# A change to a kernel

A Trainium2 kernel in Tile. Each change is traced through the code before it is run; then its result is given, and at the end why.

## The inputs

From the reference program:

~~~python
D_MODEL = 1024
BATCH = 1
SEQ = 512
DEPTH = 2
GRID_W = 64
CTX_LEN = 256
HEAD_DIM = 64
H_ATT = 6
H_KV = 2
H_RET = 4
H_SSD = 6
SSD_GROUPS = 2
SSD_STATE = 128
SSD_CONV = 5
D_ATT = H_ATT * HEAD_DIM
D_KV = H_KV * HEAD_DIM
D_RET = H_RET * HEAD_DIM
D_SSD = H_SSD * HEAD_DIM
D_XBC = D_SSD + 2 * SSD_GROUPS * SSD_STATE
D_MIX = D_ATT + D_RET + D_SSD
D_FF = 4 * D_MODEL
IN_SPLITS = (D_ATT, D_KV, D_KV, D_RET, D_RET, D_RET, D_RET, D_SSD, D_XBC, 2 * H_SSD)
D_IN = sum(IN_SPLITS)
Q_BLOCK = 128
CHUNK = 128
ROPE_THETA = 10000.0
EPS = 1e-6
F32 = jnp.float32
kernel_name = 'hybrid_parallel_heads_dit_block'
_first_inputs = setup_inputs
_narrow_inputs = setup_inputs
~~~

The reference program's inputs, by name, type and shape:

~~~text
x: float32 [1, 512, 1024]
c: float32 [1, 1024]
ctx: float32 [1, 256, 1024]
c_ctx: float32 [1024]
w_mod: float32 [2, 1024, 6144]
b_mod: float32 [2, 6144]
norm_g: float32 [2, 4, 1024]
w_in: float32 [2, 1024, 2956]
w_out: float32 [2, 1024, 1024]
q_norm_g: float32 [2, 64]
k_norm_g: float32 [2, 64]
ret_decay_logit: float32 [2, 2, 4]
ret_gn_g: float32 [2, 256]
ret_gn_b: float32 [2, 256]
ssd_conv_w: float32 [2, 5, 896]
ssd_conv_b: float32 [2, 896]
ssd_dt_bias: float32 [2, 2, 6]
ssd_a_log: float32 [2, 2, 6]
ssd_d: float32 [2, 6]
ssd_norm_g: float32 [2, 384]
w_ff1: float32 [2, 1024, 4096]
w_ff2: float32 [2, 4096, 1024]
~~~

## The kernel

This version passes the check below. Parts that the changes do not touch are left out, as marked.

~~~python
from contextlib import ExitStack
import numpy as np
import concourse.bass as bass
import concourse.tile as tile
from concourse import mybir
from concourse._compat import with_exitstack
F32 = mybir.dt.float32
F32R = mybir.dt.float32r
F16 = mybir.dt.float16
I32 = mybir.dt.int32
BF16 = mybir.dt.bfloat16
AF = mybir.ActivationFunctionType
# ... lines 13 to 15 left out
DRAM = bass.MemoryType.DRAM
D = 1024
SEQ = 512
CTX = 256
TOK = SEQ + CTX
DEPTH = 2
KC = D // 128
FF = 4 * D
# ... lines 24 to 31 left out
def shape_constants():
# ... lines 33 to 37 left out
    half = 32
    inv = np.float32(THETA) ** (-np.arange(0, half, 2, dtype=np.float32) / np.float32(half))
# ... lines 40 to 57 left out
def run(gen, n=99):
    for _ in range(n):
        if next(gen, 0) == 0:
            break
@with_exitstack
def tile_hybrid_backbone(
# ... lines 64 to 73 left out
    w_out,
# ... lines 75 to 91 left out
):
    nc = tc.nc
    V, S, G, T = nc.vector, nc.scalar, nc.gpsimd, nc.tensor
    def dump(name, ap):
        if dbg is not None and name in dbg:
            nc.sync.dma_start(dbg[name], ap)
    cp = ctx.enter_context(tc.tile_pool(name="cp", bufs=1))
    sm = ctx.enter_context(tc.tile_pool(name="sm", bufs=2))
    wp = ctx.enter_context(tc.tile_pool(name="wp", bufs=1))
    pp = ctx.enter_context(tc.tile_pool(name="pp", bufs=2, space=PSUM))
    dp = ctx.enter_context(tc.tile_pool(name="dp", bufs=1, space=DRAM))
    def pA(shape, name):
        return pp.tile(shape, F32, tag="pa", name=name)
    def pB(shape, name):
        return pp.tile(shape, F32, tag="pb", name=name)
    def pC(shape, name):
        return pp.tile(shape, F32, tag="pc", name=name)
# ... lines 109 to 111 left out
    G.memset(sel, 0.0)
    G.memset(sel[:, 0:4:3], 1.0)
    ones = sel[:, 0:1]
    grp = {}
    for n in (2, 4):
        grp[n] = cp.tile([128, n], F32, name=f"grp{n}")
        G.memset(grp[n], 0.0)
        for g in range(n):
            G.memset(grp[n][g * 128 // n : (g + 1) * 128 // n, g : g + 1], 1.0)
    epsc = cp.tile([128, 1], F32, name="epsc")
    G.memset(epsc, EPS)
# ... lines 123 to 126 left out
    def rsqrt(y, xin, n, use):
# ... lines 128 to 133 left out
        for _ in range(3):
# ... lines 135 to 140 left out
    def rsqrt_mean(y, ssum, use, D=D, n=1):
        h = sm.tile([128, n], F32, tag=f"mh_{use}", name="rm_h", bufs=3 if n == 1 else 1)
        t = sm.tile([128, n], F32, tag=f"mt_{use}", name="rm_t", bufs=3 if n == 1 else 1)
        S.activation(t, ssum, AF.Sqrt, scale=1.0 / D, bias=epsc)
        V.tensor_scalar(h, ssum, -0.5 / D, -0.5 * EPS, ALU.mult, ALU.add)
# ... lines 146 to 168 left out
    def wraw(src, shape, name):
        r = wp.tile([128, 1024], F32, tag="wr", name=f"wr_{name}", bufs=3)
        v = r[:, : shape[1] * shape[2]].rearrange("p (a b) -> p a b", a=shape[1])
        for s_ap, c0, n0 in src:
            nc.sync.dma_start(v[:, :, c0 : c0 + n0], s_ap)
        return v
    def wunit(src, shape, name, lo_eng=None, pool=None):
        h = (pool or wp).tile([128, 2144 if pool is None else 2048], F32R, tag="wh", name=f"wh_{name}", bufs=2 if name[:2] == "o1" and pool else 1 if pool else 3)
        l = (pool or wp).tile([128, 2144 if pool is None else 2048], F32R, tag="wl", name=f"wl_{name}", bufs=2 if name[:2] == "o1" and pool else 1 if pool else 3)
        A, n = shape[1], shape[2]
        hv = h[:, : A * n].rearrange("p (a b) -> p a b", a=A)
        lv = l[:, : A * n].rearrange("p (a b) -> p a b", a=A)
        step = min(A, 1024 // n)
        for a0 in range(0, A, step):
            an = min(step, A - a0)
            r = wraw(src(a0, an), (128, an, n), f"{name}_{a0}")
            S.activation(hv[:, a0 : a0 + an], r, AF.Copy)
            (lo_eng or V).tensor_tensor(lv[:, a0 : a0 + an], r, hv[:, a0 : a0 + an].bitcast(F32), ALU.subtract)
        return hv, lv
    def wcols(w, k0, cols):
        return lambda a0, an: [(krows(w, k0 + a0, an, c, n), o, n) for c, o, n in cols]
    def krows(w, k0, kn, c0, cn):
        return w[k0 * 128 : (k0 + kn) * 128, c0 : c0 + cn].rearrange("(k p) n -> p k n", p=128)
# ... lines 192 to 194 left out
    cps = pC([128, 16], "cps")
# ... lines 196 to 198 left out
    S.activation(craw, cps, AF.Copy, scale=0.5)
    S.activation(cth, craw, AF.Tanh)
    csil = cp.tile([128, KC, 2], F32, name="csil")
    V.scalar_tensor_tensor(csil.rearrange("p k v -> p v k"), cth.rearrange("p (v k) -> p v k", v=2), 1.0,
                           craw.rearrange("p (v k) -> p v k", v=2), ALU.add, ALU.mult)
    chl = cp.tile([128, KC, 4], F32R, name="chl")
    V.tensor_copy(chl[:, :, 0:4:2], csil)
    V.tensor_tensor(chl[:, :, 1:4:2], csil, chl[:, :, 0:4:2].bitcast(F32), ALU.subtract)
    grow = [dp.tile([2, 2, D], F32, name=f"grow{l}") for l in range(DEPTH)]
    pcol = [cp.tile([128, R_END], F32, name=f"pcol{l}") for l in range(DEPTH)]
    abc = [cp.tile([128, 4, KC, 2], F32, name=f"abc{l}") for l in range(DEPTH)]
    def load_pcol(l):
# ... lines 211 to 220 left out
        q = pC([128, R_END], f"pps{l}")
        transpose(q, r)
        S.activation(pcol[l], q, AF.Copy)
        V.tensor_scalar(pcol[l][:, R_CW : R_CB + 7], pcol[l][:, R_CW : R_CB + 7], 0.5, None, ALU.mult)
    def mod_cols(l, sec, q, nrow):
# ... lines 226 to 229 left out
        else:
            o = pC([128, 4, nrow], f"mps{l}_{sec}")
            for k in range(4):
                transpose(o[:, k, :], q[:, k * 128 : (k + 1) * 128])
        t = sm.tile([128, 2, 4], F32, tag="mc_t", name=f"mc{l}_{sec}")
# ... lines 235 to 239 left out
        else:
            u = sm.tile([128, 4, 4], F32, tag="mc_u", name=f"mu{l}_{sec}")
            S.activation(u, o, AF.Copy)
# ... lines 243 to 251 left out
        else:
            V.tensor_tensor(t, t, bc(gcol, 1, 2), ALU.mult)
            o = pC([8, 128], f"gps{l}_{sec}")
            transpose(o, t.rearrange("p s k -> p (s k)"))
            r = sm.tile([R_END, 128], F32, tag="prow", name=f"grow{l}_{sec}", bufs=1)[:8]
            S.activation(r, o, AF.Copy)
# ... lines 258 to 260 left out
    def mod_exact(l, sec, raw, row):
        q = pB([2, 512], f"mq{l}_{sec}")
        for k in range(KC):
            v = raw(f"m{l}_{sec}_{k}")
            nc.sync.dma_start(v, w_mod[l, k * 128 : (k + 1) * 128, sec * 512 : (sec + 1) * 512])
            T.matmul(q, csil[:, k, :], v, start=k == 0, stop=k == KC - 1)
            yield
        r = row([2, 512], f"mr{l}_{sec}")
        S.activation(r, q, AF.Copy)
        mod_cols(l, sec, r, 2)
    def mod_whole(l, sec, row):
        q = pB([2, 512], f"mq{l}_{sec}")
        for u in range(4):
            r = wraw(wcols(w_mod[l], 0, [(sec * 512, 0, 512)])(2 * u, 2), (128, 2, 512), f"m{l}_{sec}_{u}")
            for k in range(2):
                T.matmul(q, csil[:, 2 * u + k, :], r[:, k], start=u + k == 0, stop=u + k == 4)
            if u == 3:
                r = row([2, 512], f"mr{l}_{sec}")
                S.activation(r, q, AF.Copy)
            yield
        mod_cols(l, sec, r, 2)
    def mod_split(l, sec, row):
        q = pB([4, 512], f"mq{l}_{sec}")
        for u in range(4):
            if u % 2 == 0:
                hu, lu = wunit(wcols(w_mod[l], 2 * u, [(sec * 512, 0, 512)]), (128, 4, 512), f"m{l}_{sec}_{u}", G)
            h, lo = hu[:, 2 * (u % 2) : 2 * (u % 2) + 2], lu[:, 2 * (u % 2) : 2 * (u % 2) + 2]
            for k in range(2):
                for w in (h, lo):
                    T.matmul(q, chl[:, 2 * u + k, :], w[:, k, :], start=(u == 0 and k == 0 and w is h),
                             stop=(u == 3 and k == 1 and w is lo))
            if u == 3:
                r = row([4, 512], f"mr{l}_{sec}")
                S.activation(r, q, AF.Copy)
            yield
        mod_cols(l, sec, r, 4)
    def mod_sums(l, sec, acc, raw=None):
        for k in range(KC):
            if raw:
                r = raw(f"m{l}_{sec}_{k}")
                nc.sync.dma_start(r, w_mod[l, k * 128 : (k + 1) * 128, sec * 512 : (sec + 1) * 512])
            else:
                if k % 2 == 0:
                    r2 = wraw(wcols(w_mod[l], 0, [(sec * 512, 0, 512)])(k, 2), (128, 2, 512), f"m{l}_{sec}_{k}")
# ... lines 305 to 311 left out
            yield
        yield
        q = pB([128, 4, 2], f"mq{l}_{sec}")
# ... lines 315 to 318 left out
    def cond_cols(n):
        m = 128 // n
        K = D // m
        r = sm.tile([R_END, 128], F32, tag="prow", name="crow_g", bufs=1)
        for s, src in enumerate((c[0], c_ctx)):
            for g in range(n):
                nc.sync.dma_start(r[s * K : (s + 1) * K, g * m : (g + 1) * m], src.rearrange("(k p) -> k p", p=m))
        q = pC([128, 2 * K], "cps_g")
# ... lines 327 to 329 left out
        S.activation(a, q, AF.Copy, scale=0.5)
# ... lines 331 to 333 left out
    def mod_groups(secs, acc, cs):
        n = len(secs)
        m = 128 // n
        for k in range(D // m):
            if k % 2 == 0:
                r2 = wp.tile([128, 1024], F32, tag="wr", name=f"wr_mg{secs[0][0]}_{secs[0][1]}_{k}", bufs=3).rearrange(
                    "p (a b) -> p a b", a=2)
                for g, (l, sec) in enumerate(secs):
# ... lines 342 to 349 left out
            yield
        yield
        q = pB([128, 2, 4, n], f"mq{secs[0][0]}_{secs[0][1]}")
# ... lines 353 to 355 left out
        r = sm.tile([128, 2, 4, n], F32, tag="mg_r", name=f"mg{secs[0][0]}_{secs[0][1]}", bufs=1)
        S.activation(r, q, AF.Copy)
        for g, (l, sec) in enumerate(secs):
            mod_cols(l, sec, r[:, :, :, g].rearrange("p s k -> p k s"), 2)
            yield
    def gate_row(pool, l, which, stream):
        g = pool.tile([128, D], F32, tag="gate", name=f"gr{l}{which}{stream}")
        nc.sync.dma_start(g, grow[l][which, stream].partition_broadcast(128))
        return g
    def norm_stat(src, junk, root=True):
        ss = sm.tile([128, 1], F32, tag="nss", name="nss", bufs=3)
        rs = sm.tile([128, 1], F32, tag="nrs", name="nrs", bufs=3)
        S.activation(junk, src, AF.Square, accum_out=ss)
# ... lines 369 to 371 left out
        V.tensor_scalar(ss, ss, 1.0 / D, EPS, ALU.mult, ALU.add)
        rsqrt(rs, ss, 1, "x")
        return rs
    def modulate(q, xv, tt, l, which, hT, lo_eng=None, ks=(0, KC), cut=KC // 2):
        st = 0 if tt < 4 else 1
        for k in range(*ks):
            A = abc[l][:, 2 * which, k, st : st + 1]
# ... lines 379 to 383 left out
        hi, lo = hT
        kk = slice(*ks)
        S.activation(hi[:, tt, kk], xv[:, kk], AF.Copy)
        (lo_eng or V).tensor_tensor(lo[:, tt, kk], xv[:, kk], hi[:, tt, kk].bitcast(F32), ALU.subtract)
    def norm_tile(src, xh, tt, l, which, hT, lo_eng=None, half_bank=None):
        rs = norm_stat(src, xh)
        S.activation(xh, src, AF.Copy, scale=rs)
        if half_bank:
            q = [half_bank([128, 4, 128], f"nps{j}") for j in range(2)]
            q = [q[k // 4][:, k % 4, :] for k in range(KC)]
        else:
            q = pA([128, KC, 128], "nps")
            q = [q[:, k, :] for k in range(KC)]
        for k in range(KC):
            transpose(q[k], xh[:, k * 128 : (k + 1) * 128])
        modulate(q, xh.rearrange("p (k t) -> p k t", k=KC), tt, l, which, hT, lo_eng)
    def mm3(o, a, b, first, last):
        T.matmul(o, a[0], b[0], start=first, stop=False)
        T.matmul(o, a[0], b[1], start=False, stop=False)
        T.matmul(o, a[1], b[0], start=False, stop=last)
    xmid = [dp.tile([TOK, D], F32, name=f"xmid{l}") for l in range(DEPTH)]
    xend = dp.tile([TOK, D], F32, name="xend")
    def rows(ap, tt):
        return ap[tt * 128 : (tt + 1) * 128, :]
    def x_in(l, tt):
        if l == 0:
            return rows(x[0], tt) if tt < 4 else rows(xctx[0], tt - 4)
        return rows(xend, tt)
    def tiles(pool, name, n=6):
        return (pool.tile([128, n, KC, 128], F32R, tag="bigh", name=f"{name}_h"),
                pool.tile([128, n, KC, 128], F32R, tag="bigl", name=f"{name}_l"))
    def big(pool, name, ntok=TOK):
        return (pool.tile([128, KC, ntok], F32R, tag="bigh", name=f"{name}_h"),
                pool.tile([128, KC, ntok], F32R, tag="bigl", name=f"{name}_l"))
    def kv_unit(l):
        return wunit(wcols(w_in[l], 0, [(KA, 0, 256), (DT0, 256, 12)]), (128, 8, 268), f"kv{l}")
    def xbc_unit(l, js, eng=None):
        n = 128 * len(js)
        return wunit(wcols(w_in[l], 0, [(XBC + js[0] * 128, 0, n)]), (128, 8, n), f"xbc{l}{js[0]}", eng)
    def mixers(l, mp, hT, alloc_mix, kvw=None):
        wc = l < DEPTH - 1
        NQ = 6 if wc else 4
# ... lines 426 to 428 left out
        n9 = lambda shape, name, dt=F32: mp.tile(shape, dt, tag="n9", name=f"{name}{l}", bufs=2)
# ... lines 430 to 440 left out
        qad = dp.tile([TOK, 384], F32, name=f"qad{l}")
        kad = dp.tile([TOK, 128], F32, name=f"kad{l}")
        vad = dp.tile([TOK, 128], F32, name=f"vad{l}")
        qrd = dp.tile([TOK, 256], F32, name=f"qrd{l}")
        krd = dp.tile([TOK, 256], F32, name=f"krd{l}")
        vrd = dp.tile([TOK, 256], F32, name=f"vrd{l}")
        sgd = dp.tile([TOK, 256], F32, name=f"sgd{l}")
        szd = dp.tile([TOK, 384], F32, name=f"szd{l}")
        ssdd = dp.tile([TOK, 384], F32, name=f"ssdd{l}")
        attd = dp.tile([384, TOK], F32, name=f"attd{l}")
# ... lines 451 to 453 left out
        hh, hl = hT
        def tm_group(name, n, cols, nt, consume, banks=(pB,), us=None):
            us = us or [wunit(wcols(w_in[l], 4 * u, cols), (128, 4, n), f"{name}{l}{u}", G if name == "qa" else None) for u in range(2)]
            for tt in range(nt):
                q = banks[tt % len(banks)]([128, 512], f"{name}p{l}{tt}")
                for k in range(KC):
                    u, i = divmod(k, KC // len(us))
                    mm3(q[:, :n], (hh[:, tt, k, :], hl[:, tt, k, :]), (us[u][0][:, i, :], us[u][1][:, i, :]), k == 0, k == KC - 1)
                consume(tt, q)
                yield
        def stage(n, name):
            return mp.tile([128, 512], F32, tag="st", name=f"st_{name}{l}", bufs=3)[:, :n]
        def rope(st, t, nh):
            t2 = s1([128, 384], "rp")[:, : nh * 64]
            sv = sinv[:, t].rearrange("p (x d) -> p x d", x=2)
            G.tensor_tensor(v4(t2)[:, :, :, 0:16], v4(st)[:, :, :, 16:32], bc(sv[:, :, 0:16], 1, nh), ALU.mult)
            G.tensor_tensor(v4(t2)[:, :, :, 16:32], v4(st)[:, :, :, 0:16], bc(sv[:, :, 16:32], 1, nh), ALU.mult)
            G.tensor_tensor(v3(st), v3(st), bc(cosv[:, t], 1, nh), ALU.mult)
            G.tensor_tensor(st, st, t2, ALU.add)
        def qk_norm(q, st, t, nh, goff, ms=None):
            n = nh * 64
            late = ms is not None
# ... lines 476 to 480 left out
            S.activation(st, q, AF.Copy)
            V.tensor_reduce(ms, v3(sq), AX.X, ALU.add)
            G.tensor_tensor(v3(st), v3(st), bc(par[:, goff : goff + 64], 1, nh), ALU.mult)
            if t < 4:
                rope(st, t, nh)
            if not late:
                V.tensor_scalar(ms, ms, 1.0 / 64, EPS, ALU.mult, ALU.add)
                rsqrt(rs, ms, nh, "qk")
                G.tensor_tensor(v3(st), v3(st), bc(rs, 2, 64), ALU.mult)
# ... lines 490 to 492 left out
        def c_kv(t, q):
            if t % 3 == 0 and l == 0:
                kvr[t // 3] = kvt[:, t : t + 3, :]
            elif t % 3 == 0:
                kvr[t // 3] = wp.tile([128, D], F32, tag="wr", name=f"kvr{l}{t}", bufs=3)[:, 0:768].rearrange(
                    "p (t c) -> p t c", t=3)
            S.activation(kvr[t // 3][:, t % 3, :], q[:, 0:256], AF.Copy)
            V.tensor_tensor(dtr[:, t, :], q[:, 256:268], par[:, P_DTB : P_DTB + 12], ALU.add)
        run(tm_group("kv", 268, [(KA, 0, 256), (DT0, 256, 12)], 6, c_kv, (pB, pC), kvw[:1]))
        if l:
            for i in range(2):
                G.tensor_copy(kvt[:, 3 * i : 3 * i + 3], kvr[i])
                kvr[i] = kvt[:, 3 * i : 3 * i + 3]
        def kv_post():
            for i in range(2):
                ts = slice(3 * i, 3 * i + 3)
# ... lines 509 to 517 left out
                for h in range(2):
                    k = kv[:, :, h, :]
                    G.tensor_tensor(k, k, bc(par[:, P_KG : P_KG + 64], 1, 3), ALU.mult)
                    G.tensor_tensor(k, k, bc(rs[:, :, h], 2, 64), ALU.mult)
# ... lines 522 to 524 left out
        def mod_secs(*secs):
            if l == 0:
                for s in secs:
                    yield from (mod_whole if s in (6,7,8,9,) else mod_split)(0, s, lambda shape, name: mp.tile([128, 512], F32, tag="fcol", name=name)[: shape[0]])
        def chain(*gens):
            for g in gens:
                yield from g
# ... lines 532 to 539 left out
        frow = u3([128, TOK], "frow", F32R)
        def decays():
# ... lines 542 to 546 left out
            G.memset(fcol, 0.0)
            q = pC([128, 3, 72], f"cum{l}")
# ... lines 549 to 552 left out
            for o in (0, 32):
                S.activation(fcol[:, :, o : o + 6], qc6[:, 0, :, 0:6], AF.Copy)
                S.activation(fcol[:, :, o + 6 : o + 12], qc6[:, 1, :, 6:12], AF.Copy)
# ... lines 556 to 561 left out
            G.memset(frow[64:128].bitcast(F32), 0.0)
            q = pA([64, TOK], f"frp{l}")
            for t in range(6):
                transpose(q[:, t * 128 : (t + 1) * 128], fcol[:, t, :])
            S.activation(frow[0:64], q, AF.Copy)
# ... lines 567 to 572 left out
        def conv_chunk(j):
            on = wc or j < 5
            h, lo = cwu[j]
# ... lines 576 to 578 left out
            G.memset(cin[:, 0:2], 0.0)
            G.memset(cin[:, 514:518], 0.0)
            if on:
                G.memset(cin[:, 774:776], 0.0)
            for c0, t0, t1 in ((2, 0, 512), (518, 512, 768))[: 2 if on else 1]:
                q = pB([128, 512], f"xbc{l}{j}{t0}")[:, : t1 - t0]
                qv = q.rearrange("p (t c) -> p t c", c=128)
                ts = slice(t0 // 128, t1 // 128)
                for k in range(KC):
                    mm3(qv, (h[:, k, :], lo[:, k, :]), (hh[:, ts, k, :], hl[:, ts, k, :]), k == 0, k == KC - 1)
                S.activation(cin[:, c0 : c0 + t1 - t0], q, AF.Copy)
# ... lines 590 to 602 left out
            if j < 5:
                q = pA([128, 6, 128], f"xt{l}{j}")
# ... lines 605 to 607 left out
                S.activation(o, q, AF.Copy)
        for js in ((3, 4), (5, 6), (0, 1), (2,)):
            h, lo = kvw[1] if js[0] == 3 and len(kvw) > 1 else xbc_unit(l, js)
            for i, j in enumerate(js):
                cwu[j] = (h[:, :, i * 128 : (i + 1) * 128], lo[:, :, i * 128 : (i + 1) * 128])
# ... lines 613 to 619 left out
        def ssd_mask(g):
            q = pA([128, 6, 128], f"G{l}{g}")
# ... lines 622 to 627 left out
        def ssd_head_a(h):
# ... lines 629 to 631 left out
            for d in range(2):
                r = 6 * d + h
                qf = pA([128, 6, 128], f"F{l}{h}{d}")
# ... lines 635 to 646 left out
            G.tensor_tensor(tb[:, :NQ], gf[:, 1, :NQ], bc(dtv[:, :NQ, 6 + h], 2, 128), ALU.mult)
            for t in range(NQ):
                V.scalar_tensor_tensor(tb[:, t, :], gf[:, 0, t, :], dtv[:, t, h : h + 1], tb[:, t, :], ALU.mult, ALU.add)
            G.tensor_tensor(tb[:, :NQ], tb[:, :NQ], a[:, :NQ], ALU.mult)
            mats[h] = tb
        def ssd_head_b(h):
            o = 64 * (h % 2)
            xc = slice((h // 2) * 128, (h // 2 + 1) * 128)
            for t0, t1 in ((0, 4), (4, 6))[: 2 if wc else 1]:
                q = pC([128, t1 - t0, 128], f"yi{l}{h}{t0}")
# ... lines 657 to 662 left out
        def ssd_state(i):
            for d in range(2):
                t = orders[d][i]
                st = sst[d]
                hs = slice(6 * d, 6 * d + 6)
# ... lines 668 to 671 left out
                if i > 0 and (wc or t < 4):
                    q = pC([128, 6, 64], f"in{l}{d}{i}")
# ... lines 674 to 680 left out
                if i < 5:
                    q = pC([128, 6, 64], f"ds{l}{d}{i}")
# ... lines 683 to 685 left out
                    if i == 0:
                        S.activation(st, q, AF.Copy)
# ... lines 688 to 693 left out
        G.memset(qss, 1.0)
        def c_qa(t, q):
            st = stage(384, f"qa{t}")
            qk_norm(q[:, 0:384], st, t, 6, P_QG, qss[:, t, :])
            nc.sync.dma_start(tv(qad)[:, t, :], st)
        def c_krv(t, q):
            st = stage(512, f"krv{t}")
            S.activation(st, q, AF.Copy)
# ... lines 702 to 705 left out
        def c_qg(t, q):
            st = stage(512, f"qg{t}")
            th = s1([128, 384], f"th{t}")[:, 0:256]
            S.activation(st[:, 0:256], q[:, 0:256], AF.Copy)
            S.activation(th, q[:, 256:512], AF.Tanh, scale=0.5)
            S.activation(st[:, 256:512], q[:, 256:512], AF.Copy, scale=0.5)
# ... lines 712 to 716 left out
        def c_z(t, q):
            st = stage(384, f"zt{t}")
            hz = s1([128, 384], f"zh{t}")
            S.activation(st, q[:, 0:384], AF.Tanh, scale=0.5)
            S.activation(hz, q[:, 0:384], AF.Copy, scale=0.5)
            V.scalar_tensor_tensor(st, st, 1.0, hz, ALU.add, ALU.mult)
            nc.sync.dma_start(tv(szd)[:, t, :], st)
        fill = chain(tm_group("qa", 384, [(QA, 0, 384)], NQ, c_qa), tm_group("z", 384, [(Z0, 0, 384)], NQ, c_z))
# ... lines 725 to 728 left out
        for h in range(6):
            run(fill, nf[2 * h])
            if h < 5:
                ssd_head_a(h + 1)
            run(fill, nf[2 * h + 1])
            ssd_state(h)
            if h == 0:
                for t in range(NQ):
                    (G, V)[t % 2].tensor_tensor(v3(y_tok[:, t]), v3(xs_tok[:, t]), bc(par[:, P_SD : P_SD + 6], 2, 64), ALU.mult)
            ssd_head_b(h)
        run(fill)
        ssq = sm.tile([128, 6], F32, tag="ssq", name=f"ssq{l}")
        rq = sm.tile([128, 6], F32, tag="rqs", name=f"rqs{l}")
        G.memset(ssq, 1.0)
        for t in range(NQ):
# ... lines 744 to 746 left out
            G.tensor_tensor(yv, yv, sz, ALU.mult)
# ... lines 748 to 750 left out
        for t in range(NQ):
            S.activation(y_tok[:, t, :], y_tok[:, t, :], AF.Copy, scale=rq[:, t : t + 1])
        nc.sync.dma_start(tv(ssdd, NQ), y_tok[:, :NQ, :])
        def dup_T(d, h, nt, nm):
# ... lines 755 to 757 left out
            q = pA([128, TOK], f"dT{nm}{l}")
# ... lines 759 to 761 left out
        def stack_k(d, h, nm):
            q = dup_T(d, h, 6, f"k{nm}")
            k1 = u3([128, TOK], f"k1{nm}", F32R)
            S.activation(k1, q, AF.Copy, scale=0.125)
            V.scalar_tensor_tensor(k1[64:128], q[64:128], 0.125, k1[64:128].bitcast(F32), ALU.mult, ALU.subtract)
            return k1
        def split_q(d, h, nm):
            q = dup_T(d, h, NQ, f"q{nm}")
            qh = u3([128, TOK], f"qh{nm}", F32R)
            ql = u3([128, TOK], f"ql{nm}", F32R)
            S.activation(qh[:, :NT], q, AF.Copy)
# ... lines 773 to 778 left out
        S.activation(vat[:, :, :, 0:64], vr4, AF.Copy)
# ... lines 780 to 788 left out
        def att_head(h):
# ... lines 790 to 795 left out
            main, other = (slice(64, 128), slice(0, 64)) if odd else (slice(0, 64), slice(64, 128))
            for tp in range(NQ // 2):
                k0, nk = (0, 6) if tp < 2 else (4, 2)
                PT = [m6([128, 2, 3, 256], f"PT{h}{tp}{i}", F32R) for i in range(2 if nk == 6 else 1)]
                for t in (2 * tp, 2 * tp + 1):
                    qc = slice(t * 128, (t + 1) * 128)
                    q = pA([128, nk * 128], f"s{l}{h}{t}")
# ... lines 803 to 813 left out
                    if t % 2:
                        S.activation(pf, pf, AF.Copy, scale=den[:, t : t + 1])
                    else:
                        V.tensor_scalar(pf, pf, den[:, t : t + 1], None, ALU.mult)
                    dc = slice((t % 2) * 128, (t % 2 + 1) * 128)
                    for i in range(len(PT)):
                        n = min(nk, 3)
                        q2 = pC([128, n, 128], f"pt{l}{h}{t}{i}")
                        for kt in range(n):
                            transpose(q2[:, kt, :], p[:, 3 * i + kt, :])
                        S.activation(PT[i][:, 0, :n, dc], q2, AF.Copy)
                        V.tensor_tensor(PT[i][:, 1, :n, dc], q2, PT[i][:, 0, :n, dc].bitcast(F32), ALU.subtract)
                o = pC([128, 256], f"pv{l}{h}{tp}")
# ... lines 827 to 831 left out
                S.activation(f, o[other], AF.Copy)
                V.tensor_tensor(f, f, o[main], ALU.add)
                nc.sync.dma_start(attd[h * 64 : (h + 1) * 64, tp * 256 : (tp + 1) * 256], f)
                yield
# ... lines 836 to 846 left out
        S.activation(g128, lgc, AF.Exp, scale=128.0)
# ... lines 848 to 859 left out
        def ret_prep(h):
# ... lines 861 to 866 left out
            G.tensor_tensor(kw, dup[0], bc(bc(kwt[:, h], 1, 6), 3, 64), ALU.mult)
            ps = []
            for dd, nm in zip(dup, "kq"):
                q = pA([128, TOK], f"dT{nm}r{h}{l}")
                for t in range(NQ):
                    transpose(q[:, t * 128 : (t + 1) * 128], dd[:, t].rearrange("p a b -> p (a b)"))
                ps.append(q)
            kT, qT = (u3([128, TOK], f"{nm}T{h}")[0:64] for nm in "kq")
            q2 = u3([128, TOK], f"q2{h}")
            S.activation(kT[:, :NT], ps[0][0:64, :NT], AF.Copy, scale=0.125)
            S.activation(qT[:, :NT], ps[1][0:64, :NT], AF.Copy)
# ... lines 878 to 881 left out
        def ret_head(h):
# ... lines 883 to 890 left out
            for t0, t1 in ((0, 4), (4, 6))[: 2 if wc else 1]:
                q = pC([128, t1 - t0, 128], f"rs{l}{h}{t0}")
                for t in range(t0, t1):
                    ts = slice(t * 128, (t + 1) * 128)
                    T.matmul(q[:, t - t0], kT[:, ts], qT[:, ts], start=True, stop=True)
                V.tensor_tensor(R[:, t0:t1], q, bc(W[:, 0:128], 1, t1 - t0), ALU.mult)
            ds = pC([128, 6, 64], f"rd{l}{h}")
            for t in range(6):
                T.matmul(ds[:, t], kw[:, t].rearrange("p a b -> p (a b)"), v[:, t], start=True, stop=True)
            yield
            st = mp.tile([128, 6, 64], F32, tag=f"S{h % 2}", name=f"rst{l}{h}")
            for d, t in ((0, 4), (1, 5))[: 2 if wc else 0]:
                G.memset(st[64 * d : 64 * d + 64, t], 0.0)
            for i in range(5):
                for d in range(2):
                    hp = slice(64 * d, 64 * d + 64)
# ... lines 907 to 911 left out
            yield
            y = pB([128, 6, 64], f"ry{l}{h}")
            for t in range(NQ):
                T.matmul(y[:, t], R[:, t], v[:, t], start=True, stop=False)
                T.matmul(y[:, t], q2[:, t * 128 : (t + 1) * 128], st[:, t], start=False, stop=True)
                if t % 2:
                    yield
            sq = t3([128, 6, 64], f"dsq{h}")[:, :NQ]
            var = sm.tile([128, 6], F32, tag="var", name=f"var{l}{h}")[:, :NQ]
            rs = sm.tile([128, 6], F32, tag="grs", name=f"grs{l}{h}")[:, :NQ]
            S.activation(sq, y[:, :NQ], AF.Square)
            V.tensor_reduce(var, sq, AX.X, ALU.add)
            if True and h == 3:
                rsqrt_mean(rs, var, "gn", 64, NQ)
            else:
                V.tensor_scalar(var, var, 1.0 / 64, EPS, ALU.mult, ALU.add)
                rsqrt(rs, var, NQ, "gn")
            d = ry[pr][:, :NQ, h % 2, :]
            V.tensor_tensor(d, y[:, :NQ], bc(rs, 2, 64), ALU.mult)
            V.tensor_tensor(d, d, gs[h][0], ALU.mult)
            V.tensor_tensor(d, d, gs[h][1], ALU.add)
            if h % 2:
                put_tok(3 + pr, ry[pr].rearrange("p t h d -> p t (h d)")[:, :NQ])
        def ret_gain(h):
            hs = slice(h * 64, (h + 1) * 64)
            gb = s1([128, 2, 64], f"gb{h}")
            for i, ap in enumerate((ret_gn_g[l], ret_gn_b[l])):
                nc.sync.dma_start(gb[:, i], ap[hs].partition_broadcast(128))
            a, b = (ryt[h % 2][:, c : c + 384].rearrange("p (t d) -> p t d", d=64)[:, :NQ] for c in (768, 1152))
            nc.sync.dma_start(a, tv(sgd, NQ)[:, :, hs])
            G.tensor_tensor(b, a, bc(gb[:, 1], 1, NQ), ALU.mult)
            G.tensor_tensor(a, a, bc(gb[:, 0], 1, NQ), ALU.mult)
            gs[h] = (a, b)
        def centre_v(h):
            v = vrr[:, :, h * 64 : (h + 1) * 64]
            mu = sm.tile([128, 6], F32, tag="mu", name=f"mu{l}{h}")
            V.tensor_reduce(mu, v, AX.X, ALU.add)
            V.tensor_scalar(mu, mu, 1.0 / 64, None, ALU.mult)
            V.tensor_tensor(v, v, bc(mu, 2, 64), ALU.subtract)
        def put(kc, q, scale=None, lo_eng=None):
            hi = mh[:, kc, :NT]
            S.activation(hi, q, AF.Copy, scale=1.0 if scale is None else scale)
            if scale is None:
                (lo_eng or V).tensor_tensor(ml[:, kc, :NT], q, hi.bitcast(F32), ALU.subtract)
            else:
                V.scalar_tensor_tensor(ml[:, kc, :NT], q, scale, hi.bitcast(F32), ALU.mult, ALU.subtract)
        def put_tok(kc, f):
            q = pA([128, TOK], f"sT{l}{kc}")
            for t in range(NQ):
                transpose(q[:, t * 128 : (t + 1) * 128], f[:, t, :])
            put(kc, q[:, :NT], None if kc < 5 else pcol[l][:, R_SG + kc - 5 : R_SG + kc - 4])
        def put_ssd(j):
            f = t3([128, 6, 128], f"fr{j}")
            nc.sync.dma_start(f[:, :NQ], tv(ssdd, NQ)[:, :, j * 128 : (j + 1) * 128])
            put_tok(5 + j, f)
        def put_att(j):
            f = t3([128, TOK], f"fa{j}")
            nc.sync.dma_start(f[:, :NT], attd[j * 128 : (j + 1) * 128, :NT])
            put(j, f[:, :NT], None, G)
        fill = chain(tm_group("krv", 512, [(KR, 0, 512)], 6, c_krv),
                     tm_group("qg", 512, [(QR, 0, 256), (GR, 256, 256)], NQ, c_qg), mods_gen)
        att_prep(0)
        for h in range(6):
            if h < 5:
                att_prep(h + 1)
# ... lines 977 to 983 stand in the diff
        nc.sync.dma_start(vrr, tv(vrd))
# ... lines 985 to 1040 stand in the diff
            if tt in (0, 4):
# ... lines 1042 to 1059 stand in the diff
        geng = geng or V
        junk = pool.tile([128, 512], F32, tag="junk", name="junk", bufs=2)
# ... lines 1062 to 1067 stand in the diff
            geng.tensor_tensor(t[:, hv[j]], o[j], gate[:, hv[j]], ALU.mult)
        V.tensor_tensor(ss[:, 0:1], ss[:, 0:1], ss[:, 1:2], ALU.add)
        rsqrt_mean(rs, ss[:, 0:1], "o")
        for cs in hv if hT is None and tt == SEQ // 128 - 1 else (slice(0, D),):
            V.scalar_tensor_tensor(xt[:, cs], t[:, cs], rs, xt[:, cs], ALU.mult, ALU.add)
            nc.sync.dma_start(xdst[:, cs], xt[:, cs])
        if hT is not None:
            norm_tile(xt, t, tt, nl, nwhich, hT, eng, half_bank)
    def load_w1(l, b, v, eng=None):
        return wunit(wcols(w_ff1[l], 0, [(b * 512 + v * 256, 0, 256)]), (128, 8, 256), f"f{l}{b}{v}", eng)
    def ff1_part(q, h2T, w, fc, t0, t1):
        hh, hl = h2T
        wh, wl = w
        fs = slice(fc * 128, (fc + 1) * 128)
        ts = slice(t0 // 128, t1 // 128)
        qv = q[:, t0:t1].rearrange("p (t c) -> p t c", c=128)
        for k in range(KC):
            mm3(qv, (wh[:, k, fs], wl[:, k, fs]), (hh[:, ts, k, :], hl[:, ts, k, :]), k == 0, k == KC - 1)
    def ff_begin(l, h2T):
        w = load_w1(l, 0, 0)
        if l < DEPTH - 1:
            q = [pA([128, TOK], f"f1{l}00{fc}") for fc in range(2)]
            for fc in range(2):
                ff1_part(q[fc], h2T, w, fc, 0, 512)
            return (w,), q
        w = (w, load_w1(l, 0, 1))
        q = [pA([128, 2, 512], f"f1{l}0{i}") for i in range(2)]
        q = [q[i // 2][:, i % 2] for i in range(4)]
        for i in range(2):
            ff1_part(q[i], h2T, w[i // 2], i % 2, 0, 256)
        return w, q
    def ff_phase(l, fp, h2T, pre, alloc_next):
        wc = l < DEPTH - 1
        NQ = 6 if wc else 4
        NT = NQ * 128
        kvw = []
        acc = [fp.tile([128, D], F32, tag="acc", name=f"acc{l}{t}", bufs=NQ) for t in range(NQ)]
        NB = FF // 512
        w1, qpre = pre
        secs = [[(0, 10), (0, 11)]] + [[(1, s + i) for i in range(4)] for s in range(0, 12, 4)] if wc else []
        ga = lambda m, s: fp.tile([128, 2, 512], F32, tag="ga", name=f"ga{m}_{s}", bufs=2)
        cs = {n: cond_cols(n) for n in (2, 4)} if wc else None
        mods_gen = (y for s in secs for y in mod_groups(s, ga(*s[0]), cs[len(s)]))
        for b in range(NB):
            if wc and b == 1:
                load_pcol(l + 1)
            uu = []
            for v in range(2):
                w = (w1[v] if v < len(w1) else load_w1(l, 0, 1)) if b == 0 else w1 if v == 0 else load_w1(l, b, 1)
                for fc in range(2):
                    if b == 0 and 2 * v + fc < len(qpre):
                        q = qpre[2 * v + fc]
                        spans = ((512, 768),) if wc else ((256, 512),)
                    else:
                        q = pA([128, TOK], f"f1{l}{b}{v}{fc}")
                        spans = ((0, 512), (512, 768)) if wc else ((0, 512),)
                    for t0, t1 in spans:
                        ff1_part(q, h2T, w, fc, t0, t1)
                    uh = fp.tile([128, NT], F32R, tag="uh", name=f"uh{l}", bufs=4)
                    ul = fp.tile([128, NT], F32R, tag="ul", name=f"ul{l}", bufs=4)
                    r = fp.tile([128, D], F32, tag="xt", name=f"r{l}", bufs=3)[:, :NT]
                    S.activation(r, q[:, :NT], AF.Relu)
                    G.tensor_tensor(r, r, r, ALU.mult)
                    V.tensor_copy(uh, r)
                    V.tensor_tensor(ul, r, uh.bitcast(F32), ALU.subtract)
                    uu.append((uh, ul))
                    run(mods_gen, 3 if b else 1)
            w2 = [wunit(wcols(w_ff2[l], b * 4 + v * 2, [(0, 0, 1024)]), (128, 2, 1024), f"g{l}{b}{v}", G if b == 0 and l in (1,) and v == 0 else None) for v in range(2)]
# ... lines 1136 to 1138 left out
            def ff2(tt, fpart):
                cols = slice(tt * 128, (tt + 1) * 128)
                if tt not in qs:
                    qs[tt] = [P([128, 512], f"f2{l}{b}{tt}{half}") for half, P in enumerate((pB, pC))]
                for half in range(2):
                    ns = slice(half * 512, (half + 1) * 512)
                    for f in fpart:
                        mm3(qs[tt][half], (uu[f][0][:, cols], uu[f][1][:, cols]),
                            (w2[f // 2][0][:, f % 2, ns], w2[f // 2][1][:, f % 2, ns]), f == 0, f == 3)
            for tt in range(NQ):
# ... lines 1149 to 1152 left out
                for half in range(2):
                    ns = slice(half * 512, (half + 1) * 512)
                    if b == 0:
                        V.tensor_copy(acc[tt][:, ns], qs[tt][half])
                    else:
                        V.tensor_tensor(acc[tt][:, ns], acc[tt][:, ns], qs[tt][half], ALU.add)
                if tt == 2 and b < NB - 1:
                    w1 = load_w1(l, b + 1, 0)
                elif wc and b == NB - 1 and tt == 2:
                    kvw.append(kv_unit(l + 1))
                run(mods_gen, 1)
                if wc and b == NB - 1 and tt == 5:
                    kvw.append(xbc_unit(l + 1, (3, 4), G))
                if wc and b == NB - 1 and tt == 0:
                    run(mods_gen, 999)
                if b == NB - 1:
# ... lines 1169 to 1171 left out
                    dst = rows(xend, tt) if wc else rows(out[0], tt)
                    sandwich(fp, (acc[tt][:, 0:512], acc[tt][:, 512:1024]), g2, rows(xmid[l], tt), dst, tt, l + 1, 0,
                             hTn if wc else None, G if tt < NQ - 1 else V, 3, None, G if not wc and tt < NQ - 1 else V)
        return (hTn, kvw) if wc else None
    pars = {}
    def load_par(l):
        pars[l] = cp.tile([128, P_END], F32, tag="par", name=f"par{l}")
        for o, n, ap in (
            (P_QG, 64, q_norm_g[l]),
            (P_KG, 64, k_norm_g[l]),
            (P_DTB, 12, dt_bias[l].rearrange("a b -> (a b)")),
            (P_AL, 12, a_log[l].rearrange("a b -> (a b)")),
            (P_RD, 8, ret_decay[l].rearrange("a b -> (a b)")),
            (P_SD, 6, ssd_d[l]),
        ):
            nc.sync.dma_start(pars[l][:, o : o + n], ap.partition_broadcast(128))
    def start(mp, hT):
        raws = [lambda name, tag=tag, n=n: mp.tile([128, 776], F32, tag=tag, name=name, bufs=n)[:, :512]
                for tag, n in (("u3", 6), ("t3", 4))]
        acc = mp.tile([128, 1536], F32, tag="m6", name="acc_m", bufs=3)[:, :1024].rearrange("p (s n) -> p s n", s=2)
        def weave(a, b):
            for _ in a:
                next(b, None)
                yield
            yield from b
        row = lambda shape, name: mp.tile([128, 512], F32, tag="fcol", name=name)[: shape[0]]
        def gens():
            yield from mod_exact(0, 0, raws[0], row)
            yield from weave(mod_exact(0, 2, raws[0], row), mod_sums(0, 1, acc, raws[1]))
            yield from mod_exact(0, 3, raws[1], row)
        gemv = gens()
        kvw = []
        big9 = [mp.tile([128, 2304], F32, tag="n9", name=f"x9{i}", bufs=2) for i in range(2)]
        big6 = [mp.tile([128, 1536], F32, tag="m6", name=f"x6{i}", bufs=3) for i in range(2)]
        xT = [b[:, o : o + D] for b, o in ((big9[0], 0), (big9[0], D), (big9[1], 0), (big9[1], D), (big6[0], 0), (big6[1], 0))]
        ss = sm.tile([128, 6], F32, tag="xss", name="xss", bufs=1)
        rs = sm.tile([128, 6], F32, tag="xrs", name="xrs", bufs=1)
        for tt in range(6):
            nc.sync.dma_start(xT[tt], x_in(0, tt))
        for tt in range(6):
            junk = pA([128, D], f"xj{tt}")
            S.activation(junk, xT[tt], AF.Square, accum_out=ss[:, tt : tt + 1])
        V.tensor_scalar(ss, ss, 1.0 / D, EPS, ALU.mult, ALU.add)
        rsqrt(rs, ss, 6, "x")
        for tt in range(6):
            S.activation(xT[tt], xT[tt], AF.Copy, scale=rs[:, tt : tt + 1])
        for i in range(99):
            if next(gemv, 0) == 0:
                break
            if i == 1:
                load_pcol(0)
            if i == 16:
                kvw.append(kv_unit(0))
            if i >= 7 and (i - 7) % 2 == 0 and i < 7 + 6 * 2:
                tt = (i - 7) // 2
                q = pA([128, KC, 128], f"xps{tt}")
                for k in range(KC):
                    transpose(q[:, k, :], xT[tt][:, k * 128 : (k + 1) * 128])
                qf = q.rearrange("p k t -> p (k t)")
                S.activation(xT[tt][:, 0:512], qf[:, 0:512], AF.Copy)
                (S.activation(xT[tt][:, 512:1024], qf[:, 512:1024], AF.Copy) if False else V.tensor_copy(xT[tt][:, 512:1024], qf[:, 512:1024]))
        for h in range(2):
            for tt in range(6):
                xv = xT[tt].rearrange("p (k t) -> p k t", k=KC)
                modulate([xv[:, k, :] for k in range(KC)], xv, tt, 0, 0, hT, None, (4 * h, 4 * h + 4), 4 * h + 2)
        load_par(0)
        return kvw
    L = ExitStack()
    pa = L.enter_context(tc.tile_pool(name="pa", bufs=1))
    hT = tiles(pa, "h0")
# ... lines 1242 to 1248 stand in the diff
    with tc.tile_pool(name="c0", bufs=1) as cpool:
        pre = wout_phase(0, cpool, mixT, h2T)
    L.close()
    dump("h20", h2T[0].bitcast(F32))
    load_par(1)
    with tc.tile_pool(name="f0", bufs=1) as fp:
        hT, kvw = ff_phase(0, fp, h2T, pre, lambda: tiles(pr, "h1"))
# ... lines 1256 to 1262 stand in the diff
    with tc.tile_pool(name="c1", bufs=1) as cpool:
        pre = wout_phase(1, cpool, mixT, h2T)
    R.close()
    with tc.tile_pool(name="f1", bufs=1, side="right") as fp:
        ff_phase(1, fp, h2T, pre, None)
    L.close()
_INS = ["x", "c", "ctx", "c_ctx", "w_mod", "b_mod", "norm_g", "w_in", "w_out", "q_norm_g", "k_norm_g",
        "ret_decay_logit", "ret_gn_g", "ret_gn_b", "ssd_conv_w", "ssd_conv_b", "ssd_dt_bias", "ssd_a_log",
        "ssd_d", "ssd_norm_g", "w_ff1", "w_ff2"]
def kernel(**inputs):
    import concourse.bacc as bacc
    from concourse.bass_utils import run_bass_kernel_spmd
    nc = bacc.Bacc("TRN2", target_bir_lowering=False, num_devices=1)
    arrays = {f"in_{n}_dram": np.ascontiguousarray(np.asarray(inputs[n])) for n in _INS}
    cst, rel = shape_constants()
    arrays["cst_dram"] = cst
    arrays["rel_dram"] = rel
    aps = [nc.dram_tensor(n, a.shape, mybir.dt.from_np(a.dtype), kind="ExternalInput").ap() for n, a in arrays.items()]
    o = nc.dram_tensor("out_0_dram", (1, SEQ, D), F32, kind="ExternalOutput").ap()
    with tile.TileContext(nc) as tc:
        tile_hybrid_backbone(tc, *aps, o)
    r = run_bass_kernel_spmd(nc, [arrays], core_ids=[0])
    return r.results[0]["out_0_dram"]
~~~

## The check

Each version is built for the chip and then run in the instruction-level simulator with its race detector on. The run must end, and the outputs must be finite and agree with the reference within bounds. A version can fail by a data race, a semaphore race, a deadlock, NaN or inf, wrong values, a read of memory that it has not written, or a refusal by the build. The simulator fills memory that was never written with NaN and refuses most reads of bytes that still belong to an earlier tile. Tile gives a tile its slot at its first write; tiles of one tag take their slots in the order in which the code first writes them, while other ready work may be reordered; a deadlock over slots is found when the kernel is built.

## Change 1, to the kernel above

~~~diff
--- before.py
+++ after.py
@@ -977,7 +977,8 @@
             else:
                 ret_decay(0)
             for _ in att_head(h):
-                run(fill, 1)
+                run(fill, 1 if h < 4 else 5)
+        run(fill)
         mixT = alloc_mix()
         mh, ml = mixT
         vrr = m6([128, 6, 256], "vrr")
@@ -985,56 +986,54 @@
         ret_prep(0)
         centre_v(0)
         ryt = [m6([128, 1536], f"ry{i}") for i in range(2)]
-        puts = [lambda j=j: put_ssd(j) for j in range(3)] + [lambda j=j: put_att(j) for j in range(3)]
-        wpre = None
-        wo = iter(())
+        wo = wout_begin(l, mixT, stage, [lambda j=j: put_ssd(j) for j in range(3)] + [lambda j=j: put_att(j) for j in range(3)])
+        next(wo)
         for h in range(4):
-            if h == (3, 2)[l] and l in (0,1,):
-                wpre = wout_units(l, (0,))
-            if h == (3, 3)[l] and wpre:
-                wo = wout_begin(l, mixT, wpre, 6)
             if h < 3:
                 ret_decay(h + 1)
                 ret_prep(h + 1)
                 centre_v(h + 1)
             for i, _ in enumerate(ret_head(h)):
-                run(fill, 5)
                 if i == 1:
                     ret_gain(h)
-                if i in (0,2) and puts:
-                    puts.pop(0)()
                 run(wo, 2)
-        run(fill)
         run(wo)
-        return mixT, wpre
-    WO_ORDER = [5, 6, 7, 0, 1, 2, 3, 4]
-    def wout_unit(l, half, u, pool=None):
-        return wunit(wcols(w_out[l], 4 * u, [(half * 512, 0, 512)]), (128, 4, 512), f"o{l}{half}{u}", None, pool)
-    def wout_units(l, halves):
-        us = {(half, u): wout_unit(l, half, u) for half in halves for u in ((1, 0) if half == 0 else (1,))}
-        return us, [None, None], [0, 0]
-    def wout_part(mixT, us, q, half, k, cols, first, last):
+        return mixT
+    WO_FIRST = ((5, 6), (7, 0), (1, 2))
+    WO_LAST = (3, 4)
+    opd = [dp.tile([TOK, D], F32, name=f"opd{l}") for l in range(DEPTH)]
+    def wout_unit(l, ks):
+        src = lambda a0, an: [(krows(w_out[l], ks[a0], 1, 0, D), 0, D)]
+        return wunit(src, (128, 2, D), f"o{l}{ks[0]}")
+    def wout_part(mixT, w, q, i, k, cols, half, first, last):
         mh, ml = mixT
-        h, lo = us[half, k // 4]
-        mm3(q, (mh[:, k, cols], ml[:, k, cols]), (h[:, k % 4, :], lo[:, k % 4, :]), first, last)
-    def wout_begin(l, mixT, pre, n):
-        us, q, done = pre
-        for i in range(n):
-            half, j = divmod(i, 6)
-            if i == 0:
-                t = pA([128, 2, 512], f"op{l}0")
-                q[:] = [t[:, 0], t[:, 1]]
-            wout_part(mixT, us, q[half], half, WO_ORDER[j], slice(0, 128), j == 0, False)
-            done[half] = j + 1
-            yield
+        h, lo = w
+        ns = slice(half * 512, (half + 1) * 512)
+        mm3(q, (mh[:, k, cols], ml[:, k, cols]), (h[:, i, ns], lo[:, i, ns]), first, last)
+    def wout_begin(l, mixT, stage, puts):
+        NQ = 6 if l < DEPTH - 1 else 4
+        us = []
+        for n, ks in enumerate(WO_FIRST):
+            us.append(wout_unit(l, ks))
+            for _ in ks:
+                puts.pop(0)()
+        yield
+        for tt in range(NQ):
+            cols = slice(tt * 128, (tt + 1) * 128)
+            for half in range(2):
+                q = pB([128, 512], f"ob{l}{tt}{half}")
+                for u, ks in enumerate(WO_FIRST):
+                    for i, k in enumerate(ks):
+                        wout_part(mixT, us[u], q, i, k, cols, half, u + i == 0, u + i == 3)
+                    if u == 1:
+                        yield
+                o = stage(512, f"ob{tt}{half}")
+                S.activation(o, q, AF.Copy)
+                nc.sync.dma_start(rows(opd[l], tt)[:, half * 512 : (half + 1) * 512], o)
+                yield
     def wout_phase(l, cpool, mixT, h2T):
         NQ = 6 if l < DEPTH - 1 else 4
-        mixT, wpre = mixT
-        us, q0, done = wpre or ({}, [None, None], [0, 0])
-        for half in range(2):
-            for u in (1, 0):
-                if (half, u) not in us:
-                    us[half, u] = wout_unit(l, half, u, cpool if half == 1 and (u == 0 or l == 1) else None)
+        w = wout_unit(l, WO_LAST)
         for tt in range(NQ):
             cols = slice(tt * 128, (tt + 1) * 128)
             st = 0 if tt < 4 else 1
@@ -1042,18 +1041,17 @@
                 g1 = gate_row(cpool, l, 0, st)
             q = []
             for half in range(2):
-                d = done[half] if tt == 0 else 0
-                q.append(q0[half] if tt == 0 and q0[0] is not None else (pB, pC)[tt % 2]([128, 512], f"op{l}{half}{tt}"))
-                for i in range(d, KC):
-                    wout_part(mixT, us, q[half], half, WO_ORDER[i], cols, i == 0, i == KC - 1)
+                q.append((pB, pC)[tt % 2]([128, 512], f"op{l}{half}{tt}"))
+                for i, k in enumerate(WO_LAST):
+                    wout_part(mixT, w, q[half], i, k, cols, half, i == 0, i == 1)
             last = tt == NQ - 1
             if last:
                 pre = ff_begin(l, h2T)
-            sandwich(cpool, q, g1, x_in(l, tt), rows(xmid[l], tt), tt, l, 1, h2T, V, 2, pC if last else None)
+            sandwich(cpool, q, g1, x_in(l, tt), rows(xmid[l], tt), tt, l, 1, h2T, V, 2, pC if last else None, V if last else G, rows(opd[l], tt))
         for i in range(2, len(pre[1])):
             ff1_part(pre[1][i], h2T, pre[0][i // 2], i % 2, 0, 256)
         return pre
-    def sandwich(pool, o, gate, xsrc, xdst, tt, nl, nwhich, hT, eng, bufs=2, half_bank=None, geng=None):
+    def sandwich(pool, o, gate, xsrc, xdst, tt, nl, nwhich, hT, eng, bufs=2, half_bank=None, geng=None, part=None):
         xt = pool.tile([128, D], F32, tag="xt", name="xt", bufs=bufs)
         t = pool.tile([128, D], F32, tag="tt", name="tt", bufs=bufs)
         nc.sync.dma_start(xt, xsrc)
@@ -1062,6 +1060,11 @@
         ss = sm.tile([128, 2], F32, tag="oss", name="oss", bufs=3)
         rs = sm.tile([128, 1], F32, tag="ors", name="ors", bufs=3)
         hv = (slice(0, 512), slice(512, 1024))
+        if part is not None:
+            nc.sync.dma_start(t, part)
+            for j in range(2):
+                V.tensor_tensor(t[:, hv[j]], t[:, hv[j]], o[j], ALU.add)
+            o = [t[:, hv[j]] for j in range(2)]
         for j in range(2):
             S.activation(junk, o[j], AF.Square, accum_out=ss[:, j : j + 1])
         for j in range(2):
@@ -1242,7 +1245,7 @@
     with tc.tile_pool(name="m0", bufs=1, side="right") as mp:
         kvw = start(mp, hT)
         mixT = mixers(0, mp, hT, lambda: big(pa, "mix0"), kvw)
-    dump("mix0", mixT[0][0].bitcast(F32))
+    dump("mix0", mixT[0].bitcast(F32))
     R = ExitStack()
     pr = R.enter_context(tc.tile_pool(name="pr", bufs=1, side="right"))
     h2T = tiles(pr, "h20")
@@ -1256,7 +1259,7 @@
     dump("h1", hT[0].bitcast(F32))
     with tc.tile_pool(name="m1", bufs=1) as mp:
         mixT = mixers(1, mp, hT, lambda: big(pr, "mix1", SEQ), kvw)
-    dump("mix1", mixT[0][0].bitcast(F32))
+    dump("mix1", mixT[0].bitcast(F32))
     L = ExitStack()
     pa = L.enter_context(tc.tile_pool(name="pa1", bufs=1))
     h2T = tiles(pa, "h21", 4)
~~~

### Trace

1. Hunks in order.
 - Attention loop: `run(fill, 1 if h < 4 else 5)`, then `run(fill)` before `alloc_mix()`. Touches the order of `fill` against `bigh`/`bigl`.
 - Retention loop: `wo = wout_begin(...)` and `next(wo)` come first, puts move into it, and `run(wo, 2)` replaces `run(fill, 5)`. Touches tags `t3`, `pa`, `pb`, `wh`, `wl`, `wr`, `st`.
 - New `WO_FIRST`, `WO_LAST`, DRAM `opd`, `wout_unit` with shape (128, 2, D), and a new `wout_part` index.
 - `wout_phase` multiplies only rows 3 and 4 and passes `geng` and `part`.
 - `sandwich` gains `part`, a DMA into `t`, and V adds.
 - The `dump` calls index a flat `mixT`.

2. Does `fill` finish? Its l=0 part is 6 `krv` steps, 6 `qg` steps and four yields per section of the mods. `att_head` yields NQ//2 = 3 times, so heads 0 to 3 run 12 steps (all of krv and qg) and heads 4 and 5 run 30 more. `run(fill)` then allows 99. For l=1 there are 2 yields per head, so 8 + 20 steps against 10 needed. `vrd`, `sgd` and the rest are thus complete in program order before `nc.sync.dma_start(vrr, tv(vrd))`.

3. Can `mix0` wait for ever for `h0`? Both take `tag="bigh"` in `pa` with bufs=1, so the first write of `mh` needs every read of `hT` done. Those reads sit in `tm_group` (`hh[:, tt, k, :]`), and that generator is drained before `alloc_mix()`. Nothing in `ret_prep`, `ret_head` or the puts, as printed, reads `hh`. The early drain makes this safer than the old order.

4. Which rows of `mh` exist when the units use them? The puts list is ssd 0, 1, 2, then att 0, 1, 2. `put_ssd(j)` calls `put_tok(5 + j)`; `put_att(j)` calls `put(j)`. For ks=(5,6) the pops write 5 and 6; for (7,0) they write 7 and 0; for (1,2) they write 1 and 2. All happen before the first `yield`, which `next(wo)` reaches. Rows 3 and 4 come from `put_tok(3 + pr, ...)` at h=1 and h=3, and `WO_LAST = (3, 4)` is read only in `wout_phase`. The eight rows appear once each.

5. `wout_unit` shapes: A=2, n=1024, `step = min(2, 1) = 1`. Trip a0=0 calls `krows(w_out[l], ks[0], 1, 0, D)`, giving [128,1,1024]; trip a0=1 takes `ks[1]`. `wraw` uses 1*1024 of its 1024 columns, and h uses 2048 of 2144. The row chosen by `ks[a0]` matches `h[:, i, ns]` with `i` the position in `ks`.

6. Accumulation flags: `u + i == 0` holds only at (0,0); `u + i == 3` only at (2,1), the last pair. The values between are 1, 1, 2, 2. `mm3` sets start on its first matmul alone and stop on its last alone. In `wout_phase`, i==0 starts and i==1 stops. The Trainium skill's PSUM page says `first_mm` clears bits over the bank and quadrants it writes; each `q` is a whole [128,512] fp32 tile, one bank, so another open group in the same bank would be needed for harm. The open `y` of `ret_head` is a separate `pb` tile and hence another bank.

7. Is there a slot cycle in `pb`, bufs=2? `y` is held over its yields, three for NQ=6. After `next(wo)` the generator stands before tt=0. `run(wo, 2)` goes to the yield after u=1, then through u=2, the ACT copy and the DMA to the second yield. Each call therefore completes exactly one (tt, half). `q` takes the other slot and is released by its own copy, which does not depend on `y`. At tt=0 and at the last trip (tt=5, half=1) the pattern is equal. 12 halves need 24 yields, and the closing `run(wo)` takes any remainder.

8. `wh`/`wl`, bufs=3: the three units fill all slots until the last `ob` group. Does any code between ask for a fourth? Mods ran in the drained `fill`; printed `ret_prep` and `ret_head` call no `wunit`. The next request is `w = wout_unit(l, WO_LAST)`, written after `run(wo)` in program order, and it waits on matmuls that do not need it. In `wout_phase` l=0 holds `w` plus one w1; l=1 holds `w` plus two, which is three. It fits.

9. `t3`, bufs=4: six put tiles are requested after `ret_prep(0)` only, whereas earlier the first one followed `ret_prep(0)` and `ret_prep(1)`. Each is freed by its own transposes, or by its own copy and subtract. Part of `ret_prep` is left out, but its live set at this point cannot have grown. `pa`: `put_tok` takes one tile and evacuates it; the old long-held `op` tile is gone.

10. `st`, bufs=3: `o = stage(512, ...)` is [128,512], written by ACT from PSUM and read by one DMA, then free. The destination `rows(opd[l], tt)[:, half * 512 : ...]` is [128,512] in DRAM. With NQ=6 rows 0 to 767 are written; with NQ=4 rows 0 to 511. `wout_phase` reads `rows(opd[l], tt)` for the same tt range, both halves. Are the DMAs ordered? The Trainium skill's DMA page says the same queue does not order a write and a later read; a wait on completion is needed. `opd` is a tile of pool `dp`, so accesses to it are tracked and the read carries that wait.

11. `sandwich` operands. Its signature ends `bufs, half_bank, geng, part`, and the call gives `2, pC if last else None, V if last else G, rows(opd[l], tt)`, in position. `nc.sync.dma_start(t, part)` is the first write of all 1024 columns. `V.tensor_tensor(t[:, hv[j]], t[:, hv[j]], o[j], ALU.add)` has one PSUM input, within the PSUM page's limit of one for VectorE. `geng` becomes G: does it touch PSUM? `o` has been rebound to slices of `t`, so `geng.tensor_tensor(t[:, hv[j]], o[j], gate[:, hv[j]], ALU.mult)` is all SBUF, in place at equal addresses. The squares on ACT read `t` before that write, and the tile's access history orders it. The `ff_phase` call leaves part=None, so `o` stays the SBUF `acc`.

12. `pc` at the last tile: tt=5 (l=0) and tt=3 (l=1) pick `pC`, both slots. `half_bank` is `pC` too, in `norm_tile`. The two `op` tiles are released after the V adds, earlier than before, and `norm_tile` follows them. `ff_begin` takes both `pa` slots and the last tile avoids `pa`. No cycle.

13. Values: the sum is rows {5,6,7,0,1,2} rounded to fp32, plus rows {3,4}. Square, gate and residual all use the complete sum, because the adds precede the squares. `mixT[0].bitcast(F32)` now meets a tile, since `mixers` returns the pair. Removing the `cpool` units lowers space; `opd` is in DRAM.

14. Weighing: no fault was found. The riskiest new access is the gate multiply on GpSimd, closed by `o = [t[:, hv[j]] for j in range(2)]`. The next is all three `wh` slots held through the retention heads, closed by the drained `fill`. Some risk remains in left-out lines of `ret_prep` and `ret_head`. The forecast is that the version passes.

Verdict before the run: it passes the check (chance of passing: 88 in 100).

### Result

The version passed the check. It also gave the right result on a Trainium2 chip.

## Why change 1 passed

A near version deadlocked:

~~~text
DeadlockException: Deadlock detected!
Tile rst02_4784 (needed by I-4785, InstMemset from kernel.py::903) is waiting for a slot of tag 'S0' of pool 'm0' (bufs=1); all of that tag's slots are held by rst00_4244.
Tile rst03_4878 (needed by I-4879, InstMemset from kernel.py::903) is waiting for a slot of tag 'S1' of pool 'm0' (bufs=1); all of that tag's slots are held by rst01_4557.
Tile wh_m0_5_2_4172 (needed by I-4176, InstActivation from kernel.py::185) is waiting for a slot of tag 'wh' of pool 'wp' (bufs=3); all of that tag's slots are held by wh_o01_4101, wh_o05_4044, wh_o07_4076.
[cut]
~~~

From that version to this one:

~~~diff
--- before.py
+++ after.py
@@ -978,5 +978,6 @@
                 ret_decay(0)
             for _ in att_head(h):
-                run(fill, 1)
+                run(fill, 1 if h < 4 else 5)
+        run(fill)
         mixT = alloc_mix()
         mh, ml = mixT
@@ -994,9 +995,7 @@
                 centre_v(h + 1)
             for i, _ in enumerate(ret_head(h)):
-                run(fill, 5)
                 if i == 1:
                     ret_gain(h)
                 run(wo, 2)
-        run(fill)
         run(wo)
         return mixT
~~~

The easiest place to break is tag `wh`/`wl` with `bufs=3`. Before the head loop, `wout_begin` loads three units, and none is free until the last `ob` group has read it. Any `wunit` written between those points waits for all that work.

The new order prevents this with `run(fill, 1 if h < 4 else 5)` in the attention loop, which drains `fill` before `mixT = alloc_mix()`. The sections that `mods_gen` puts into `fill` are thus written before `wo = wout_begin(...)`.

The near version still ran `run(fill, 5)` inside `for i, _ in enumerate(ret_head(h))`. Its message, from the build, names the consequence: `wh_m0_5_2_4172`, the u=2 unit of section 5 in `mod_split`, waits while `wh_o05_4044`, `wh_o07_4076` and `wh_o01_4101` hold every slot. Those units are released only by later `ob` groups. `rst02_4784` and `rst03_4878` wait for states of heads 0 and 1, so the heads stopped too. The message is cut before the link back. It is likely the two `pb` slots: `mod_split` keeps its `q` open from u=0, while `y` and the `ob` tiles need the same tag.

The rule comes from the check's slot order and the message: a tile needing a full tag waits for a release, and a cycle stops the build. With `fill` drained, no printed line in the head loop asks for a fourth `wh` tile.

The trace in hindsight. Step 8 decided it: three held units, and "Mods ran in the drained `fill`". Step 7 correctly added one finished `ob` half per `run(wo, 2)`, 12 halves in 24 yields. Step 2's counts hold: 12 steps, then 30; for the second layer 28 against 10.

Step 3 is false where it says of the `hT` reads "Those reads sit in `tm_group`": `conv_chunk` also reads `hh[:, ts, k, :]` and `hl[:, ts, k, :]`. The conclusion there stands in the result. Its last sentence is also off: the old loop already ran 18 steps (12 in the second layer) before `alloc_mix()`, enough for all of krv and qg, so for `bigh` the early drain changes nothing. Step 1 says that `run(wo, 2)` replaces `run(fill, 5)`; in the diff `run(wo, 2)` is an unchanged line, and `run(fill, 5)` is only removed.

Step 14 put the GpSimd multiply above the `wh` slots; the near run shows the slots are where it broke. Steps 2, 8 and 9 lean on left-out lines of `mods_gen`, `ret_prep` and `ret_head`. The pass settles that the build finds no slot cycle there, and the chip gave the right result.

To carry over. When a change holds every slot of a weight tag across a loop, check that each generator interleaved with that loop which asks for the same tag is drained before the first held tile is written.
